# A change to a kernel

A Trainium2 kernel in Tile. Each change is traced through the code before it is run; then its result is given, and at the end why.

## The inputs

From the reference program:

~~~python
D_MODEL = 2048
BATCH = 1
SEQ = 512
DEPTH = 1
CHUNK = 64
MIX_WIDTH = D_MODEL
POOL_WIDTH = MIX_WIDTH // 2
POOL_WINDOWS = (2, 4, 8, 16)
POOL_GROUP = POOL_WIDTH // len(POOL_WINDOWS)
HGRN_WIDTH = MIX_WIDTH - POOL_WIDTH
HGRN_HEAD_DIM = 128
HGRN_HEADS = HGRN_WIDTH // HGRN_HEAD_DIM
IN_WIDTH = POOL_WIDTH + 4 * HGRN_WIDTH
D_FF = 4 * D_MODEL
EPS = 1e-6
kernel_name = "hybrid_pool_hgrn2_sandwich_block"
_drawn_inputs = setup_inputs
def setup_inputs(seed: int = 0) -> dict:
    key = jax.random.key(seed)
    ks = jax.random.split(key, 16)
    f32 = jnp.float32
    nrm = lambda k, s, sc: jax.random.normal(k, s, f32) * sc
    gain = lambda k, s: 1.0 + 0.05 * jax.random.normal(k, s, f32)
    return {
        "x": jax.random.normal(ks[0], (BATCH, SEQ, D_MODEL), f32),
        "w_in": nrm(ks[1], (DEPTH, D_MODEL, IN_WIDTH), D_MODEL ** -0.5),
        "pool_w": nrm(ks[2], (DEPTH, len(POOL_WINDOWS), POOL_GROUP, POOL_GROUP), POOL_GROUP ** -0.5),
        "pool_b": nrm(ks[3], (DEPTH, len(POOL_WINDOWS), POOL_GROUP), 0.02),
        "pool_scale": gain(ks[4], (DEPTH, POOL_WIDTH)),
        "lb_logits": nrm(ks[5], (DEPTH + 1, HGRN_WIDTH), 0.5),
        "hgrn_norm_w": gain(ks[6], (DEPTH, HGRN_WIDTH)),
        "w_out": nrm(ks[7], (DEPTH, MIX_WIDTH, D_MODEL), MIX_WIDTH ** -0.5),
        "norm_mix_pre": gain(ks[8], (DEPTH, D_MODEL)),
        "norm_mix_post": gain(ks[9], (DEPTH, D_MODEL)),
        "norm_mlp_pre": gain(ks[10], (DEPTH, D_MODEL)),
        "norm_mlp_post": gain(ks[11], (DEPTH, D_MODEL)),
        "w_mlp_in": nrm(ks[12], (DEPTH, D_MODEL, D_FF), D_MODEL ** -0.5),
        "w_mlp_out": nrm(ks[13], (DEPTH, D_FF, D_MODEL), D_FF ** -0.5),
    }
def setup_inputs(seed=0):
    import zlib
    import numpy as np
    out = dict(_drawn_inputs(seed))
    spreads = {}
    factors = {'pool_b': 5.34}
    for name, (base, spread) in spreads.items():
        noise = np.random.default_rng([zlib.crc32(name.encode()), seed]).standard_normal(out[name].shape)
        drawn = base * np.exp(spread * noise) if base else spread * noise
        out[name] = __import__('jax').numpy.asarray(drawn.astype(out[name].dtype))
    for name, factor in factors.items():
        out[name] = (out[name] * factor).astype(out[name].dtype)
    return out
~~~

## The kernel

This version passes the check below. Parts that the changes do not touch are left out, as marked.

~~~python
from contextlib import ExitStack
import concourse.bass as bass
import concourse.tile as tile
from concourse import mybir
from concourse.masks import make_identity
from concourse._compat import with_exitstack
F32 = mybir.dt.float32
F32R = mybir.dt.float32r
U32 = mybir.dt.uint32
AF = mybir.ActivationFunctionType
ALU = mybir.AluOpType
AX = mybir.AxisListType
PSUM = bass.MemoryType.PSUM
P = 128
T = 512
NT = T // P
D = 2048
DFF = 8192
HW = 1024
EPS = 1e-6
PAD = 16
LEVELS = (1, 2, 4, 8, 16, 32, 64)
# ... lines 23 to 30 left out
    pool_scale: bass.AP,
    lb_logits: bass.AP,
    hgrn_norm_w: bass.AP,
    w_out: bass.AP,
    norm_mix_pre: bass.AP,
    norm_mix_post: bass.AP,
    norm_mlp_pre: bass.AP,
    norm_mlp_post: bass.AP,
    w_mlp_in: bass.AP,
    w_mlp_out: bass.AP,
    x_t: bass.AP,
    vecs: bass.AP,
    out: bass.AP,
):
    nc = tc.nc
    ctx.enter_context(tc.manual_schedule())
    x2d = x[0]
    out2d = out[0]
    const = ctx.enter_context(tc.tile_pool(name="const", bufs=1))
    small = ctx.enter_context(tc.tile_pool(name="small", bufs=2))
    pairs = ctx.enter_context(tc.tile_pool(name="pairs", bufs=6))
    wraw = ctx.enter_context(tc.tile_pool(name="wraw", bufs=2))
    wspl = ctx.enter_context(tc.tile_pool(name="wspl", bufs=2))
    dram = ctx.enter_context(tc.tile_pool(name="dram", bufs=1, space=bass.MemoryType.DRAM))
    psg_pool = tc.tile_pool(name="psg", bufs=4, space=PSUM)
    psg = psg_pool.__enter__()
    pss_pool = tc.tile_pool(name="pss", bufs=4, space=PSUM)
    pss = pss_pool.__enter__()
    hg = tc.tile_pool(name="hg", bufs=1)
    hgp = hg.__enter__()
    late = {}
    def junk_tile(shape, name):
        if "tp2" in late:
            return late["tp2"].tile(shape, F32, tag="junk", bufs=1, name=name)
        return hgp.tile(shape, F32, tag="junk", bufs=2, name=name)
    x2_dram = dram.tile([T, D], F32, name="x2_dram")
    h1_dram = dram.tile([DFF // 512, 2, P, 4, 256], F32, name="h1_dram")
    ident = const.tile([P, P], F32, name="ident")
    make_identity(nc, ident)
    ones = const.tile([P, P], F32, name="ones")
    nc.gpsimd.memset(ones, 1.0)
    ones_r = hgp.tile([P, P], F32R, name="ones_r")
    nc.vector.tensor_copy(ones_r, ones)
    masks = {}
    for m in LEVELS[:-2]:
        nb = 64 // m
        mk = hgp.tile([P, nb, m], F32, name=f"mask{m}")
        nc.gpsimd.memset(mk, 1.0)
        nc.gpsimd.affine_select(out=mk, in_=mk, compare_op=ALU.is_ge, fill=0.0,
                                base=0, pattern=[[-2 * m, nb], [0, m]], channel_multiplier=1)
        nc.gpsimd.affine_select(out=mk, in_=mk, compare_op=ALU.is_ge, fill=0.0,
                                base=m - 1, pattern=[[2 * m, nb], [0, m]], channel_multiplier=-1)
        masks[m] = mk
    edge = {}
    for w in (2, 4, 8, 16):
        e = hgp.tile([P, w], F32, name=f"edge{w}")
        for c in range(w):
            nc.gpsimd.memset(e[:, c:c + 1], float(w) / float(c + 1))
        edge[w] = e
    voff = {"npre": 0, "mpre": 16, "hnw": 32, "pscale": 40, "lb0": 48, "lb1": 56, "pb": 64}
    vec = const.tile([P, 72], F32, name="vec")
    nc.sync.dma_start(vec, vecs)
    eps_t = const.tile([P, 1], F32, name="eps_t")
    nc.vector.memset(eps_t, EPS)
    warm = const.tile([P, 1], F32, name="warm")
    nc.scalar.activation(out=warm, in_=ones[:, 0:1], func=AF.Sqrt)
    def vcol(nm, i):
        return vec[:, voff[nm] + i:voff[nm] + i + 1]
    def vcols(nm, n):
        return vec[:, voff[nm]:voff[nm] + n]
    def rsqrt_tiny(dst, m_ap, n):
        s = small.tile([P, n], F32, name="rs_s")
        nc.scalar.activation(out=s, in_=m_ap, func=AF.Sqrt)
        nc.vector.reciprocal(out=dst, in_=s)
        t = small.tile([P, n], F32, name="rs_t")
        nc.vector.tensor_tensor(out=t, in0=dst, in1=dst, op=ALU.mult)
        nc.vector.tensor_tensor(out=t, in0=t, in1=m_ap, op=ALU.mult)
        nc.vector.tensor_scalar(out=t, in0=t, scalar1=-0.5, scalar2=1.5, op0=ALU.mult, op1=ALU.add)
        nc.vector.tensor_tensor(out=dst, in0=dst, in1=t, op=ALU.mult)
    def mean_eps(dst, ss, n):
        nc.vector.tensor_scalar(out=dst, in0=ss, scalar1=1.0 / n, scalar2=EPS, op0=ALU.mult, op1=ALU.add)
    def row_bcast(dst, col):
        dg = junk_tile([P, NT, P], "rb_dg")
        nc.vector.tensor_tensor(out=dg, in0=ident.unsqueeze(1).to_broadcast([P, NT, P]),
                                in1=col.unsqueeze(2).to_broadcast([P, NT, P]), op=ALU.mult)
        yield 2
        ps = pss.tile([P, T], F32, tag="s", name="rb_ps")
        nc.tensor.matmul(ps, ones, dg.rearrange("p a b -> p (a b)"), start=True, stop=True)
        nc.scalar.copy(out=dst, in_=ps)
    class Clock:
        def __init__(self):
            self.tasks = []
        def add(self, gen, wait=0):
            self.tasks.append([wait, gen])
        def tick(self):
            for tk in list(self.tasks):
                if tk[0] > 0:
                    tk[0] -= 1
                if tk[0] == 0:
                    try:
                        tk[0] = next(tk[1])
                    except StopIteration:
                        self.tasks.remove(tk)
        def drain(self):
            while self.tasks:
                self.tick()
# ... lines 137 to 141 left out
    def w_dma(pieces=1):
        g = w_dma_gen(pieces)
        if pieces > 1:
            return g
        next(g, None)
    def w_dma_gen(pieces):
# ... lines 148 to 154 left out
        raw = wraw.tile([P, 4, 512], F32, tag="raw", name=f"wr{i}")
# ... lines 156 to 161 left out
    def w_split_gen(pieces):
# ... lines 163 to 169 left out
        hi = wspl.tile([P, 4, 512], F32R, tag="hi", name=f"wh{i}")
        lo = wspl.tile([P, 4, 512], F32R, tag="lo", name=f"wl{i}")
        wtiles[i] = (hi, lo)
        n = 4 // pieces
        for k in range(0, 4, n):
            ks = slice(k, k + n)
            nc.scalar.copy(out=hi[:, ks, :], in_=raw[:, ks, :])
            nc.vector.tensor_tensor(out=lo[:, ks, :], in0=raw[:, ks, :], in1=hi[:, ks, :].bitcast(F32),
# ... lines 178 to 180 left out
    def w_split(pieces=2):
        for _ in w_split_gen(pieces):
            pass
    def new_pair(nm):
        t = pairs.tile([P, 2, 4, 512], F32R, tag="pp", name=nm)
        return t[:, 0], t[:, 1]
    unit_no = [0]
    def take_unit():
        i = unit_no[0]
        unit_no[0] += 1
        while wnext["split"] <= i:
            w_split()
            w_dma()
        return wtiles.pop(i)
    def first_block(banks, act, w, kt):
        (ah, al), (wh, wl) = act, w
        for oi, (l, r) in enumerate(((wh, ah), (wh, al), (wl, ah))):
            for j in range(4):
                nc.tensor.matmul(banks[j], l[:, kt, j * P:(j + 1) * P], r[:, kt, :], start=oi == 0, stop=False)
    def block(bank, act, w, j, w_stationary, first, last, kts=range(4)):
        (ah, al), (wh, wl) = act, w
        js = slice(j * P, (j + 1) * P)
        for kt in kts:
            if w_stationary:
# ... lines 205 to 209 left out
            for oi, (l, r) in enumerate(ops):
                nc.tensor.matmul(bank, l, r, start=first and kt == 0 and oi == 0,
                                 stop=last and kt == 3 and oi == 2)
    def new_banks(name):
        return [psg.tile([P, 512], F32, tag="g", name=f"{name}_{j}") for j in range(4)]
    def gemm_group(name, acts, w_stationary, evac, feeder=None, merge=0, during=None):
        banks = None
        n = len(acts)
        for ui in range(n - merge):
            act = acts[ui]
            if banks is None:
# ... lines 221 to 262 left out
            for j in range(4):
                block(banks[j], act, w, j, w_stationary, ui == 0, ui == n - 1)
                if feeder and ui == n - 1 and j < 3:
                    if j == 2:
                        next(nb, None)
                        for jj in range(3):
                            evac(jj, banks[jj])
# ... lines 270 to 273 left out
                if feeder and (ui, j) == (n - 2, 3):
                    nb = norm1()
                    next(nb)
                if j < 2:
                    next(sp, None)
                    if j == 1:
                        w_dma()
                clock.tick()
        if merge:
            ws = []
            for _ in range(merge):
                if wnext["split"] <= unit_no[0]:
                    w_split(4)
# ... lines 287 to 290 left out
            for j in range(4):
                for k in range(merge):
                    ui = n - merge + k
                    block(banks[j], acts[ui], ws[k], j, w_stationary, ui == 0, ui == n - 1)
                    if ui == n - 1:
# ... lines 296 to 308 left out
    NC = DFF // 512
    xT = [new_pair(f"xT{u}") for u in range(4)]
    ss_x = const.tile([P, NT, 2], F32, name="ss_x")
    rstd1 = const.tile([P, NT], F32, name="rstd1")
    rbc = const.tile([P, T], F32, name="rbc")
    xts = []
    for u in range(4):
        xt = hgp.tile([P, NT, 512], F32, tag=("Q", "K", "V", "ST")[u], name=f"xt{u}")
# ... lines 317 to 326 left out
    for k in range(2):
        xr = pairs.tile([P, 2, D], F32, tag="pp", name=f"xrow{k}")
        for t in range(2):
            x_rows.append(xr[:, t])
    def load_rows(*ts):
        for t in ts:
            nc.sync.dma_start(x_rows[t], x2d[t * P:(t + 1) * P, :])
    def keep_warm(n):
        ps = pss.tile([P, P], F32, tag="s", name="warm_ps")
        for _ in range(n):
            nc.tensor.matmul(ps, ident, ones, start=True, stop=True)
    keep_warm(10)
    def feed_x(u, kt):
        ph, pl = xT[u]
        src = xts[u][:, kt, :]
        gain = vcol("npre", u * 4 + kt)
        if (u, kt) == (0, 0):
            nc.vector.tensor_scalar(out=ph[:, kt, :], in0=src, scalar1=gain, scalar2=None, op0=ALU.mult)
        else:
            nc.scalar.activation(out=ph[:, kt, :], in_=src, func=AF.Copy, scale=gain)
        nc.vector.scalar_tensor_tensor(out=pl[:, kt, :], in0=src, scalar=gain, in1=ph[:, kt, :].bitcast(F32),
                                       op0=ALU.mult, op1=ALU.subtract)
    def norm1():
        for t in range(4):
            for h in range(2):
                half = x_rows[t][:, h * 1024:(h + 1) * 1024]
                nc.scalar.activation(out=half, in_=half, func=AF.Square, accum_out=ss_x[:, t, h:h + 1])
        ssr = small.tile([P, NT], F32, name="ssr")
        nc.vector.tensor_reduce(out=ssr, in_=ss_x, axis=AX.X, op=ALU.add)
        mean_eps(ssr, ssr, D)
        rsqrt_tiny(rstd1, ssr, NT)
        return row_bcast(rbc, rstd1)
    lbv = hgp.tile([P, 8], F32, name="lbv")
    nomlb = hgp.tile([P, 8], F32, name="nomlb")
    omlb = hgp.tile([P, 8], F32, name="omlb")
    def lower_bound_task():
        mx = small.tile([P, 8], F32, name="lb_mx")
        e0 = small.tile([P, 8], F32, name="lb_e0")
        e1 = small.tile([P, 8], F32, name="lb_e1")
        nc.vector.tensor_tensor(out=mx, in0=vcols("lb0", 8), in1=vcols("lb1", 8), op=ALU.max)
        nc.vector.tensor_tensor(out=e0, in0=vcols("lb0", 8), in1=mx, op=ALU.subtract)
        nc.vector.tensor_tensor(out=e1, in0=vcols("lb1", 8), in1=mx, op=ALU.subtract)
# ... lines 369 to 377 left out
    def pool_chunk(c, tags):
        st = {}
        UW = PAD + T
        def evac(j, bank):
            if j == 0:
                st["U"] = hgp.tile([P, 4, UW], F32, tag=tags[0], name=f"pu{c}")
                nc.gpsimd.memset(st["U"][:, :, 0:PAD], 0.0)
                st["pw"] = hgp.tile([P, 2, 2, 256], F32, tag="ST", name=f"pw{c}")
                nc.sync.dma_start(st["pw"], pool_w[0, 2 * c:2 * c + 2].rearrange("g (ct p) o -> p g ct o", p=P))
            nc.vector.tensor_tensor(out=st["U"][:, j, PAD:], in0=bank, in1=rbc, op=ALU.mult)
        def task():
            U = st["U"]
            A = hgp.tile([P, 4, UW], F32, tag=tags[1], name=f"pa{c}")
            B = hgp.tile([P, 4, UW], F32, tag=tags[2], name=f"pb{c}")
            def add(dst, src, sh, lo, sl):
                nc.vector.tensor_tensor(out=dst[:, sl, lo:], in0=src[:, sl, lo:], in1=src[:, sl, lo - sh:UW - sh],
                                        op=ALU.add)
            def diff(g, w, s):
                sl = slice(2 * g, 2 * g + 2)
                nc.vector.tensor_tensor(out=s[:, sl, PAD:PAD + w], in0=s[:, sl, PAD:PAD + w],
                                        in1=edge[w].unsqueeze(1).to_broadcast([P, 2, w]), op=ALU.mult)
                nc.vector.scalar_tensor_tensor(out=s[:, sl, PAD:], in0=s[:, sl, PAD:], scalar=1.0 / w,
                                               in1=U[:, sl, PAD:], op0=ALU.mult, op1=ALU.subtract)
            lo2, hi2 = slice(0, 2), slice(2, 4)
            pw = hgp.tile([P, 2, 2, 2, 256], F32R, tag="K", name=f"ps{c}")
            dh, dl = new_pair(f"pd{c}")
            nc.scalar.copy(out=pw[:, 0], in_=st["pw"])
            nc.vector.tensor_tensor(out=pw[:, 1], in0=st["pw"], in1=pw[:, 0].bitcast(F32), op=ALU.subtract)
            def split(g, sl, s):
                nc.scalar.copy(out=dh[:, sl], in_=s[:, sl, PAD:])
                nc.vector.tensor_tensor(out=dl[:, sl], in0=s[:, sl, PAD:], in1=dh[:, sl].bitcast(F32), op=ALU.subtract)
# ... lines 409 to 432 left out
            for g, (w, s) in enumerate(ws):
                for o in range(2):
                    ps = pss.tile([P, 512], F32, tag="s", name="pps")
                    for ct in range(2):
                        wh, wl = (pw[:, k, g, ct, o * P:(o + 1) * P] for k in range(2))
                        j = 2 * g + ct
                        nc.tensor.matmul(ps, wh, dh[:, j], start=ct == 0, stop=False)
                        nc.tensor.matmul(ps, wh, dl[:, j], start=False, stop=False)
                        nc.tensor.matmul(ps, wl, dh[:, j], start=False, stop=ct == 1)
                    j = 2 * g + o
                    y = U[:, j, PAD:]
                    nc.vector.tensor_scalar(out=y, in0=ps, scalar1=vcol("pb", 4 * c + j),
                                            scalar2=vcol("pscale", 4 * c + j), op0=ALU.add, op1=ALU.mult)
                    nc.scalar.copy(out=ph[:, j, :], in_=y)
                    nc.vector.tensor_tensor(out=pl[:, j, :], in0=y, in1=ph[:, j, :].bitcast(F32), op=ALU.subtract)
                    yield 1
        return evac, task
    class Hgrn:
        def __init__(self, c):
            self.c = c
        def evac_f(self, j, bank):
            if j == 0:
                self.F = hgp.tile([P, 4, T], F32, tag="F", name=f"F{self.c}")
            nc.vector.tensor_tensor(out=self.F[:, j, :], in0=bank, in1=rbc, op=ALU.mult)
        def gates(self):
            self.K = hgp.tile([P, 4, T], F32, tag="K", name=f"K{self.c}")
            for hp in range(2):
                hs = slice(2 * hp, 2 * hp + 2)
                nc.scalar.activation(out=self.F[:, hs], in_=self.F[:, hs], func=AF.Sigmoid)
                yield 1
                for h in (2 * hp, 2 * hp + 1):
                    hh = 4 * self.c + h
                    nc.vector.tensor_scalar(out=self.K[:, h, :], in0=self.F[:, h, :], scalar1=1.0,
                                            scalar2=nomlb[:, hh:hh + 1], op0=ALU.subtract, op1=ALU.mult)
                    nc.vector.tensor_scalar(out=self.F[:, h, :], in0=self.F[:, h, :], scalar1=omlb[:, hh:hh + 1],
                                            scalar2=lbv[:, hh:hh + 1], op0=ALU.mult, op1=ALU.add)
                yield 1
        def evac_q(self, j, bank):
            if j == 0:
                self.Q = hgp.tile([P, 4, T], F32, tag="Q", name=f"Q{self.c}")
            nc.vector.tensor_tensor(out=self.Q[:, j, :], in0=bank, in1=rbc, op=ALU.mult)
            if j == 0:
                clock.add(chain(self.scores, self.states), 0)
        def evac_v(self, t, bank):
            if t == 0:
                self.V = hgp.tile([P, NT, 512], F32, tag="V", name=f"V{self.c}")
            nc.scalar.activation(out=self.V[:, t, :], in_=bank, func=AF.Copy, scale=rstd1[:, t:t + 1])
        def evac_g(self, t, bank):
            if t == 0:
                self.G = hgp.tile([P, NT, 512], F32, tag="K", name=f"G{self.c}")
            nc.scalar.activation(out=self.G[:, t, :], in_=bank, func=AF.Sigmoid, scale=rstd1[:, t:t + 1])
        def scores(self):
            F, Q, K = self.F, self.Q, self.K
            self.ST = hgp.tile([P, 4, NT, P], F32, tag="ST", name=f"ST{self.c}")
            sc = hgp.tile([P, 2, 2, 512], F32R, tag="V", name=f"sc{self.c}")
            def col_products(i, a, b):
                pr = junk_tile([P, 512], "pr")
                nc.vector.tensor_tensor(out=pr.rearrange("p (h x) -> p h x", h=a.shape[1]), in0=a, in1=b, op=ALU.mult)
                nc.scalar.copy(out=sc[:, i, 0], in_=pr)
                nc.vector.tensor_tensor(out=sc[:, i, 1], in0=pr, in1=sc[:, i, 0].bitcast(F32), op=ALU.subtract)
            def col_sums(i):
                ps = pss.tile([P, 512], F32, tag="s", name="cps")
                nc.tensor.matmul(ps, ones_r, sc[:, i, 0], start=True, stop=False)
                nc.tensor.matmul(ps, ones_r, sc[:, i, 1], start=False, stop=True)
                return ps
            def diag(h):
                nc.vector.tensor_tensor(out=self.ST[:, h], in0=col_sums(h % 2).rearrange("p (w t) -> p w t", t=P),
                                        in1=ident.unsqueeze(1).to_broadcast([P, NT, P]), op=ALU.mult)
            def halves(x, hp, k):
                return x[:, 2 * hp:2 * hp + 2].rearrange("p h (b two) -> p h b two", two=2)[:, :, :, k]
            for h in range(4):
                col_products(h % 2, Q[:, h:h + 1], K[:, h:h + 1])
                nc.vector.tensor_tensor(out=Q[:, h], in0=Q[:, h], in1=F[:, h], op=ALU.mult)
                yield 2
                diag(h)
            for hp in range(2):
                col_products(hp, halves(Q, hp, 1), halves(K, hp, 0))
                self.decay(1, hp)
                yield 2
                self.merge(1, hp, col_sums(hp))
            for m in LEVELS[1:]:
                for hp in range(2):
                    self.level(m, hp)
                    yield 1
        def level(self, m, hp):
            nb = 64 // m
            hs = slice(2 * hp, 2 * hp + 2)
            Q, K = self.Q[:, hs], self.K[:, hs]
            ps = pss.tile([P, 2, NT, nb, m], F32, tag="s", name="lps")
            mb = m if m >= 32 else P
            for h in range(2):
                for w in range(NT):
                    for r in range(0, P, 2 * m if m >= 32 else P):
                        b0, b1 = (r // (2 * m), r // (2 * m) + 1) if m >= 32 else (0, nb)
                        rhs = Q[:, h, w * P:(w + 1) * P].rearrange("p (b two i) -> p b two i", two=2, i=m)
                        nc.tensor.matmul(ps[r:r + mb, h, w, b0:b1], K[:, h, w * P + r:w * P + r + mb],
                                         rhs[:, b0:b1, 1, :], start=True, stop=True)
            self.decay(m, hp)
            self.merge(m, hp, ps.rearrange("p h w b i -> p (h w b i)"))
        def decay(self, m, hp):
            hs = slice(2 * hp, 2 * hp + 2)
            NB = 2 * T // (2 * m)
            Qv, Kv, Fv = (x[:, hs].rearrange("p h (b two i) -> p (h b) two i", two=2, i=m)
                          for x in (self.Q, self.K, self.F))
            nc.vector.tensor_tensor(out=Qv[:, :, 1, :], in0=Qv[:, :, 1, :],
                                    in1=Fv[:, :, 0, m - 1:m].to_broadcast([P, NB, m]), op=ALU.mult)
            nc.vector.tensor_tensor(out=Kv[:, :, 0, :], in0=Kv[:, :, 0, :],
                                    in1=Fv[:, :, 1, m - 1:m].to_broadcast([P, NB, m]), op=ALU.mult)
            nc.vector.tensor_tensor(out=Fv[:, :, 1, m - 1:m], in0=Fv[:, :, 1, m - 1:m],
                                    in1=Fv[:, :, 0, m - 1:m], op=ALU.mult)
        def merge(self, m, hp, ps):
            nb = 64 // m
            dst = self.ST[:, 2 * hp:2 * hp + 2].rearrange("p h w (b two i) -> p (h w) b two i", two=2, i=m)
            src = ps.rearrange("p (x b i) -> p x b i", b=nb, i=m)
            if m >= 32:
                for b in range(nb):
                    r = slice(2 * m * b, 2 * m * b + m)
                    nc.scalar.copy(out=dst[r, :, b, 1, :], in_=src[r, :, b, :])
            else:
                mk = masks[m].bitcast(U32).unsqueeze(1).to_broadcast([P, 8, nb, m])
                nc.vector.copy_predicated(dst[:, :, :, 1, :], mk, src)
        def states(self):
            self.S = []
            kts = {}
            for h in range(5):
                if h < 4:
                    tp = pss.tile([P, NT, P], F32, tag="s", name="ktps")
                    for w in range(3):
                        nc.tensor.transpose(out=tp[:, w, :], in_=self.K[:, h, w * P:(w + 1) * P], identity=ident)
                    kts[h] = hgp.tile([P, 3, P], F32, tag="KT", bufs=2, name="kt")
                    nc.scalar.copy(out=kts[h], in_=tp[:, 0:3, :])
                if h:
                    g = h - 1
                    kv = pss.tile([P, NT, P], F32, tag="s", name="kvps")
                    for w in range(3):
                        nc.tensor.matmul(kv[:, w, :], kts[g][:, w, :], self.V[:, w, g * P:(g + 1) * P],
                                         start=True, stop=True)
                    S = hgp.tile([P, 3, P], F32, tag=f"S{g}", name=f"S{self.c}_{g}")
                    nc.vector.tensor_copy(S[:, 0, :], kv[:, 0, :])
                    for w in (1, 2):
                        nc.vector.scalar_tensor_tensor(out=S[:, w, :], in0=S[:, w - 1, :],
                                                       scalar=self.F[:, g, w * P + 127:w * P + 128],
                                                       in1=kv[:, w, :], op0=ALU.mult, op1=ALU.add)
                    self.S.append(S)
                yield 1
        def outputs(self):
            c = self.c
            ssh = small.tile([P, 4, NT], F32, name="ssh")
            for h in range(4):
                hs = slice(h * P, (h + 1) * P)
                po = pss.tile([P, NT, P], F32, tag="s", name="po")
                for w in range(NT):
                    nc.tensor.matmul(po[:, w, :], self.ST[:, h, w, :], self.V[:, w, hs], start=True, stop=w == 0)
                    if w:
                        nc.tensor.matmul(po[:, w, :], self.Q[:, h, w * P:(w + 1) * P], self.S[h][:, w - 1, :],
                                         start=False, stop=True)
                nc.vector.tensor_tensor(out=self.G[:, :, hs], in0=po, in1=self.G[:, :, hs], op=ALU.mult)
                sq = junk_tile([P, 512], "junk")
                nc.scalar.activation(out=sq.rearrange("p (w e) -> p w e", e=P), in_=self.G[:, :, hs], func=AF.Square)
                nc.vector.tensor_reduce(out=ssh[:, h, :], in_=sq.rearrange("p (w e) -> p w e", e=P),
                                        axis=AX.X, op=ALU.add)
                yield 1
            rh = small.tile([P, 4, NT], F32, name="rh")
# ... lines 596 to 600 left out
            for h in range(4):
                Gv = self.G[:, :, h * P:(h + 1) * P]
                nc.vector.tensor_tensor(out=Gv, in0=Gv, in1=rh[:, h, :].unsqueeze(2).to_broadcast([P, NT, P]),
                                        op=ALU.mult)
            yield 2
            for h in range(4):
                ps = pss.tile([P, 512], F32, tag="s", name="ops")
                for w in range(NT):
                    nc.tensor.transpose(out=ps[:, w * P:(w + 1) * P], in_=self.G[:, w, h * P:(h + 1) * P],
                                        identity=ident)
                g = vcol("hnw", 4 * c + h)
                nc.scalar.activation(out=ph[:, h, :], in_=ps, func=AF.Copy, scale=g)
                nc.vector.scalar_tensor_tensor(out=pl[:, h, :], in0=ps, scalar=g, in1=ph[:, h, :].bitcast(F32),
                                               op0=ALU.mult, op1=ALU.subtract)
                yield 1
# ... lines 616 to 624 left out
    def chain(*gens):
        for g in gens:
            yield from g()
# ... lines 628 to 641 left out
        def __len__(self):
            return 4
        def __getitem__(self, i):
            return mixp[self.order[i]]
    ss_m = const.tile([P, NT, 4], F32, name="ss_m")
    X, YZ, HI, LO, A = {}, {}, {}, {}, {}
    def late_pools():
        clock.drain()
        hg.__exit__(None, None, None)
        yp = ctx.enter_context(tc.tile_pool(name="yp", bufs=2))
        tp2 = ctx.enter_context(tc.tile_pool(name="tp2", bufs=3))
        late["tp2"], late["yp"] = tp2, yp
        ys = [yp.tile([P, 2, D], F32, tag="Y", name=f"Y{k}") for k in range(2)]
        late["Y"] = [ys[t // 2][:, t % 2, :] for t in range(NT)]
        YZ[0] = tp2.tile([P, 4, 512], F32, tag="big", bufs=1, name="YZ0")
        late["wpost"] = [tp2.tile([P, 1024], F32, tag="tmp", bufs=4, name=f"wpost{h}") for h in range(2)]
        for h, wp in enumerate(late["wpost"]):
            nc.gpsimd.dma_start(wp, norm_mix_post[0:1, h * 1024:(h + 1) * 1024].broadcast_to([P, 1024]))
            nc.scalar.mul(wp, wp, -0.5)
    def row_rstd(t):
        ss = small.tile([P, 1], F32, name="sst")
        m = small.tile([P, 1], F32, name="msq")
        y = small.tile([P, 1], F32, name="rt_y")
        r = small.tile([P, 1], F32, name="rt")
        nc.vector.tensor_reduce(out=ss, in_=ss_m[:, t, :], axis=AX.X, op=ALU.add)
        nc.scalar.activation(out=y, in_=ss, func=AF.Sqrt, scale=1.0 / D, bias=eps_t)
        mean_eps(m, ss, D)
        nc.vector.reciprocal(out=y, in_=y)
        nc.vector.scalar_tensor_tensor(out=r, in0=y, scalar=m, in1=y, op0=ALU.mult, op1=ALU.mult)
        nc.vector.scalar_tensor_tensor(out=r, in0=r, scalar=3.0, in1=y, op0=ALU.subtract, op1=ALU.mult)
        return r
    ss2 = const.tile([P, NT, 4], F32, name="ss2")
    rstd2 = const.tile([P, NT], F32, name="rstd2")
    def residual_task(t):
        Y = late["Y"]
        rt = row_rstd(t)
        for u in range(4):
            us = slice(u * 512, (u + 1) * 512)
            yv = Y[t][:, us]
            nc.vector.scalar_tensor_tensor(out=yv, in0=yv, scalar=rt, in1=late["xr", t][:, us],
                                           op0=ALU.mult, op1=ALU.add)
            if t >= 2 and u == 1:
                yield 1
        nc.gpsimd.dma_start((out2d if t < 2 else x2_dram)[t * P:(t + 1) * P, :], Y[t])
        if t < 1:
            yield 3
            row_square(t)
    def row_square(t, us=range(4)):
        for u in us:
            junk = junk_tile([P, 512], "junk")
            nc.scalar.activation(out=junk, in_=late["Y"][t][:, u * 512:(u + 1) * 512], func=AF.Square,
                                 accum_out=ss2[:, t, u:u + 1])
    def norm2_task():
# ... lines 695 to 700 left out
        ssr = small.tile([P, NT], F32, name="ssr")
        nc.vector.tensor_reduce(out=ssr, in_=ss2, axis=AX.X, op=ALU.add)
        mean_eps(ssr, ssr, D)
        rsqrt_tiny(rstd2, ssr, NT)
        yield from row_bcast(rbc, rstd2)
        late["rbc2"] = True
    def load_xr(i):
        xr = pairs.tile([P, 2, D], F32, tag="pp", name=f"xr{i}")
        for k in range(2):
            t = 2 * i + k
            nc.gpsimd.dma_start(xr[:, k], x2d[t * P:(t + 1) * P, :])
            late["xr", t] = xr[:, k]
    def evac_mix(n):
        def f(t, bank):
            if n == 0 and t == 0:
                late_pools()
            yv = late["Y"][t][:, n * 512:(n + 1) * 512]
            junk = junk_tile([P, 512], "junk")
            nc.scalar.activation(out=junk, in_=bank, func=AF.Square, accum_out=ss_m[:, t, n:n + 1])
            nc.vector.tensor_tensor(out=yv, in0=bank, in1=late["wpost"][n // 2][:, n % 2 * 512:n % 2 * 512 + 512],
                                    op=ALU.mult)
            if n == 3:
                clock.add(residual_task(t), (0, 0, 4, 3)[t])
        return f
    NP = DFF // 1024
    ORDER = (1, 2, 5, 3, 6, 7, 4)
# ... lines 727 to 735 left out
    def w_block(g, a, b, q):
        if g < NP:
            return w_mlp_in[2 * (a - 1) + q, 2 * g + b - 1]
        return w_mlp_out[2 * (g - NP) + a - 1, 2 * q + b - 1]
    def load_x(x):
        if x < 4 * NP:
            nc.sync.dma_start(X[x % 3], w_block(x // 2, 1, 1, x % 2))
    def load_yz(n):
        if n < len(yz_blocks):
            nc.sync.dma_start(YZ[n % 2], w_block(*yz_blocks[n]))
    def split_gen(k):
# ... lines 747 to 751 left out
        for h in range(2):
            ks = slice(2 * h, 2 * h + 2)
            nc.scalar.copy(out=hi[:, ks, :], in_=raw[:, ks, :])
            nc.vector.tensor_tensor(out=lo[:, ks, :], in0=raw[:, ks, :], in1=hi[:, ks, :].bitcast(F32),
# ... lines 756 to 759 left out
        if more:
            nc.gpsimd.dma_start(raw, w_block(g, *more, q), accum_op=ALU.add)
        elif i == 4:
            load_x(x + 3)
        else:
            load_yz(n + 2)
    def w_split_all(k):
        for _ in split_gen(k):
            pass
    def begin_x(x):
        X[x] = wraw.tile([P, 4, 512], F32, tag="raw", name=f"X{x}")
        load_x(x)
    def new_act(i, pool=None, tag="pp"):
        A[i] = (pool or pairs).tile([P, 2, 8, 256], F32R, tag=tag, name=f"a{i}")
    def split_in(i, q, src, neg=False):
        a = A[i][:, :, 4 * q:4 * q + 4]
        if neg:
            nc.scalar.activation(out=a[:, 0], in_=src, func=AF.Copy, scale=-1.0)
            nc.vector.scalar_tensor_tensor(out=a[:, 1], in0=src, scalar=-1.0, in1=a[:, 0].bitcast(F32),
                                           op0=ALU.mult, op1=ALU.subtract)
        else:
            nc.scalar.copy(out=a[:, 0], in_=src)
            nc.vector.tensor_tensor(out=a[:, 1], in0=src, in1=a[:, 0].bitcast(F32), op=ALU.subtract)
    def to_sum(dst, src, op):
        nc.vector.tensor_tensor(out=dst, in0=dst, in1=src, op=op)
    RM = {}
    def raw_in(tp, kh, q):
        if (tp, kh) == (2, 2):
            if q not in RM:
                RM[q] = tp2.tile([P, 4, 256], F32, tag="tmp", bufs=4, name=f"A22{q}")
            return RM[q]
        return RM[tp, kh][:, 4 * q:4 * q + 4]
    def feed_in(tp, u, engine):
        dst = raw_in(tp, 1 + u // 2, u % 2)
        for k2 in range(2):
            ps = pss.tile([P, 2, 256], F32, tag="s", name="fps")
            for k in range(2):
                c = u * 512 + (2 * k2 + k) * P
                for t in range(2):
                    nc.tensor.transpose(out=ps[:, k, t * P:(t + 1) * P],
                                        in_=late["Y"][2 * tp - 2 + t][:, c:c + P], identity=ident)
            g0 = u * 4 + 2 * k2
            if engine == "act":
                for k in range(2):
                    nc.scalar.activation(out=dst[:, 2 * k2 + k], in_=ps[:, k], func=AF.Copy,
                                         scale=vcol("mpre", g0 + k))
            else:
                gain = vec[:, voff["mpre"] + g0:voff["mpre"] + g0 + 2].unsqueeze(2).to_broadcast([P, 2, 256])
                nc.vector.tensor_tensor(out=dst[:, 2 * k2:2 * k2 + 2], in0=ps, in1=gain, op=ALU.mult)
    def during_mix(j, k):
        if (j, k) == (0, 0):
            load_yz(0)
        elif (j, k) == (2, 1):
# ... lines 813 to 815 left out
            yx = pairs.tile([P, 2, 2048], F32, tag="pp", name="YX")
            X[2], YZ[1] = (yx[:, h].rearrange("p (a b) -> p a b", a=4) for h in range(2))
            ru = pairs.tile([P, 2, 8, 256], F32, tag="pp", name="RU")
# ... lines 819 to 825 left out
        elif (j, k) == (3, 0):
            HI[0] = wspl.tile([P, 4, 512], F32R, tag="hi", name="mh0")
            LO[0] = wspl.tile([P, 4, 512], F32R, tag="lo", name="ml0")
            w_split_all(0)
    behind["dma"] = [lambda: begin_x(0), lambda: begin_x(1)]
    for n in range(4):
# ... lines 832 to 834 left out
        last = n == 3
        gemm_group(f"om{n}", MixActs(), False, evac_mix(n), merge=2 if last else 0,
                   during=during_mix if last else None)
    tp2, yp = late["tp2"], late["yp"]
    HI[1] = wspl.tile([P, 4, 512], F32R, tag="hi", name="mh1")
    LO[1] = wspl.tile([P, 4, 512], F32R, tag="lo", name="ml1")
    ps_in = [psg.tile([P, 512], F32, tag="g", name=f"mi{k}") for k in range(4)]
    PA, PG = ps_in[0:2], ps_in[2:4]
    def spl(i, q, tp, kh, neg=False):
        return lambda: split_in(i, q, raw_in(tp, kh, q), neg)
    def acc(dst, src, op, q):
        return lambda: to_sum(raw_in(*dst, q), raw_in(*src, q), op)
    def s7(q):
        return acc((1, 1), (2, 1), ALU.subtract, q)
    def s1(q):
        return acc((2, 1), (2, 2), ALU.subtract, q)
    def s2(q):
        return acc((2, 2), (1, 1), ALU.add, q)
    def s3(q):
        return acc((1, 2), (2, 2), ALU.subtract, q)
    def feed_step(tp, u, engine):
        return lambda: feed_in(tp, u, engine)
    tmp = {}
    def new_tmp(i):
        tmp[i] = tp2.tile([P, 4, 256], F32, tag="tmp", bufs=4, name=f"t{i}")
    def new_pm():
        PM.extend(pss.tile([P, 512], F32, tag="s", name=f"pm{h}") for h in range(2))
    def keep_pm():
        new_tmp("next")
        for h in range(2):
            nc.scalar.copy(out=tmp["next"][:, 2 * h:2 * h + 2], in_=PM[h].rearrange("p (a b) -> p a b", a=2))
    PM = []
    plan = {
# ... lines 868 to 876 left out
        8: ([s3(1), spl(3, 1, 1, 2)], []),
        9: ([lambda: new_act(6, yp, "Y"), spl(6, 0, 2, 2, True)], []),
        10: ([spl(6, 1, 2, 2, True)], [keep_pm]),
        11: ([lambda: new_act(7), spl(7, 0, 1, 1)], []),
        12: ([spl(7, 1, 1, 1)], []),
        13: ([lambda: load_x(2)], []),
    }
    def products_in(k, hook):
# ... lines 885 to 887 left out
        first = i in (1, 2, 5) and q == 0
        mk = [(m, kt) for m in range(4) for kt in range(4)]
        if k >= n_first:
            runs = ((0, 0), (0, 1), (1, 0), (1, 1)) if first else ((0, 0), (0, 1), (1, 1), (1, 0))
            for n, (h, part) in enumerate(runs):
                for m, kt in mk[8 * h:8 * h + 8]:
                    r = a[:, :, 4 * q + kt]
                    ms = slice(m * P, (m + 1) * P)
                    o = main[h][:, m % 2].rearrange("p (a b) -> p a b", a=2)
                    if part == 0:
                        nc.tensor.matmul(o, hi[:, kt, ms], r, start=first and kt == 0,
                                         stop=q == 1 and kt == 3 and not first, skip_group_check=True)
                    else:
                        nc.tensor.matmul(o[:, 0], lo[:, kt, ms], r[:, 0], start=False, stop=q == 1 and kt == 3,
                                         skip_group_check=True)
                hook(n)
            return
        if k == 0:
            mk.sort(key=lambda x: x[1])
        for n, (m, kt) in enumerate(mk):
            r = a[:, :, 4 * q + kt]
            ms = slice(m * P, (m + 1) * P)
            st, sp = first and kt == 0, q == 1 and kt == 3
            o = main[m // 2][:, (m % 2) * 256:(m % 2) * 256 + 256]
            for oi, (l, x) in enumerate(((hi, 0), (hi, 1), (lo, 0))):
                nc.tensor.matmul(o, l[:, kt, ms], r[:, x], start=st and oi == 0 and m % 2 == 0,
                                 stop=sp and oi == 2, skip_group_check=True)
            if n % 4 == 3:
                hook(n // 4)
    def finish_in(i, tp, c):
        t = tmp[i]
        rb = rbc[:, (tp - 1) * 256:tp * 256].unsqueeze(1).to_broadcast([P, 4, 256])
        nc.vector.scalar_tensor_tensor(out=t, in0=t, scalar=0.0, in1=rb, op0=ALU.max, op1=ALU.mult)
        yield
        nc.scalar.activation(out=t, in_=t, func=AF.Square)
        nc.gpsimd.dma_start(h1_dram[c, tp - 1], t)
    def run_ends():
        for e in list(ends):
            if next(e, "end") == "end":
                ends.remove(e)
# ... lines 928 to 932 left out
        def half(banks, s_):
            if s_ is None:
                return banks[h].rearrange("p (a b) -> p a b", a=2)
            return banks[h][:, :, s_ * 256:(s_ + 1) * 256]
        def add(j, banks, sign=ALU.add, parts=(0, 1)):
            t = tmp[j][:, 2 * h:2 * h + 2]
            for s_ in (parts if wide else (None,)):
                nc.vector.tensor_tensor(out=t, in0=t, in1=half(banks, s_), op=sign)
        def take(j, banks):
            nc.scalar.copy(out=tmp[j][:, 2 * h:2 * h + 2], in_=half(banks, 0 if wide else None))
            if wide:
                add(j, banks, parts=(1,))
# ... lines 945 to 980 left out
    M = {}
    n_in = 14 * NP
    last_in = n_in - 14
    def begin_out(d):
        if d == 1:
            M["r"] = pairs.tile([P, 2, 2, 4, 256], F32, tag="pp", name="r")
            load_r(0)
        elif d == 3:
            M["12"] = pairs.tile([P, 2, 2, 4, 256], F32R, tag="pp", name="o12")
            AO[1], AO[2] = M["12"][:, 0], M["12"][:, 1]
        elif d == 5:
            t = pairs.tile([P, 2, 2, 4, 256], F32R, tag="pp", name="o53")
            AO[5], AO[3] = t[:, 0], t[:, 1]
        elif d == 7:
            M["y1"] = yp.tile([P, 2, D], F32, tag="Y", name="YT1")
        elif d == 9:
            M["y2"] = yp.tile([P, 2, D], F32, tag="Y", name="YT2")
        elif d == 11:
            t = pairs.tile([P, 2, 2, 4, 256], F32R, tag="pp", name="o67")
            AO[6], AO[7] = t[:, 0], t[:, 1]
        elif d == 13:
            t = pairs.tile([P, 2, 2, 4, 256], F32R, tag="pp", name="o4")
            AO[4] = t[:, 0]
    AO = {}
    def load_r(p):
        if p < NP:
            for h in range(2):
                nc.sync.dma_start(M["r"][:, h].rearrange("p a j t -> p a (j t)"),
                                  h1_dram[2 * p + h].rearrange("a p j t -> p a (j t)"))
    def r_block(tp, kh):
        return M["r"][:, kh - 1, tp - 1]
    def split_a(i, src):
        a = AO[i]
        nc.scalar.copy(out=a[:, 0], in_=src)
        nc.vector.tensor_tensor(out=a[:, 1], in0=src, in1=a[:, 0].bitcast(F32), op=ALU.subtract)
    SO = {}
    def sum_a(dst, a, b, op):
        if dst not in SO:
            SO[dst] = tp2.tile([P, 4, 256], F32, tag="tmp", bufs=4, name=f"S{dst}")
        nc.vector.tensor_tensor(out=SO[dst], in0=a if a is not None else SO[1 - dst],
                                in1=b if b is not None else SO[1 - dst], op=op)
    def act_steps(p):
        return [
# ... lines 1024 to 1036 left out
    for p in range(NP):
        for n, (i, free, f) in enumerate(act_steps(p)):
            pend.append((p, i, f, n_in + 14 * p + max(free - 14, -8 + n)))
    ready = set()
    def run_pend(k, most=2):
        for _ in range(most):
            if pend and pend[0][3] <= k:
                p, i, f, _at = pend.pop(0)
                f()
                if i:
                    ready.add((p, i))
    for k in range(n_in):
        g = slots[k][0]
        before, amid = plan.get(k, ([], []))
        def hook(n):
            if n == 0:
                if "rbc2" in late:
                    run_ends()
            if n == 1:
                evac_in(k, 0)
                for f in amid:
                    f()
# ... lines 1059 to 1067 left out
        if k == n_first - 1:
# ... lines 1069 to 1071 left out
            psm_pool = tc.tile_pool(name="psm", bufs=1, space=PSUM, reuse_waits="tile")
            psm = psm_pool.__enter__()
            ps_in = [psm.tile([P, 2, 512], F32, name=f"ps{q}") for q in range(4)]
            PA, PG = ps_in[2:4], ps_in[0:2]
# ... lines 1076 to 1078 left out
    pso = ctx.enter_context(tc.tile_pool(name="pso", bufs=1, space=PSUM, reuse_waits="tile"))
    al = [pso.tile([P, 2, 512], F32, name="al0")] + [[pso.tile([P, 512], F32, name=f"al1{h}") for h in range(2)]]
    ga = [pso.tile([P, 2, 512], F32, name=f"ga{q}") for q in range(2)]
    def products(k):
# ... lines 1083 to 1088 left out
        for h, kt in hk:
            ts = slice(h * P, (h + 1) * P)
            for oi, (l, r) in enumerate(((0, hi), (0, lo), (1, hi))):
                nc.tensor.matmul(bank[h] if type(bank) is list else bank[:, h, :], a[:, l, kt, ts], r[:, kt, :],
                                 start=i in (1, 2, 5) and kt == 0 and oi == 0,
                                 stop=kt == 3 and oi == 2, skip_group_check=True)
    TARGET = {1: (1, 1, 1), 2: (1, 1, 1), 5: (2, 2, 1), 3: (1, 2, 1), 6: (1, 2, -1), 7: (2, 2, -1), 4: (2, 1, 1)}
    FIRST, LAST = (1, 5, 3, 4), (2, 6, 7, 4)
    def y_rows(t):
        return M["y1" if t < 2 else "y2"][:, t % 2]
    def evac_out(k):
# ... lines 1100 to 1102 left out
        n = 2 * q + b - 1
        cs = slice(n * 512, (n + 1) * 512)
        yv = M["y1" if tp == 1 else "y2"][:, :, cs]
        final = g == 2 * NP - 1 and i in LAST
        end = k == len(slots) - 1
        op = ALU.add if sign > 0 else ALU.subtract
        for hs in [slice(h, h + 1) for h in range(2)] if type(bank) is list else [slice(0, 2)]:
            src = bank[hs.start].unsqueeze(1) if type(bank) is list else bank
            if g == NP and i in FIRST:
                nc.scalar.copy(out=yv[:, hs], in_=src)
                continue
            nc.vector.tensor_tensor(out=yv[:, hs], in0=yv[:, hs], in1=src, op=op)
            if not final:
                continue
            def rest(hs=hs):
                for h in range(hs.start, hs.stop):
                    t = 2 * tp - 2 + h
                    junk = junk_tile([P, 512], "junk")
                    nc.scalar.activation(out=junk, in_=yv[:, h], func=AF.Square, accum_out=ss_m[:, t, n:n + 1])
                yw = M["yw", n][:, hs] if ("yw", n) in M and tp == 2 else yv[:, hs]
                wp = M["wpost"][:, cs].unsqueeze(1).to_broadcast([P, hs.stop - hs.start, 512])
                nc.vector.tensor_tensor(out=yw, in0=yv[:, hs], in1=wp, op=ALU.mult)
            if end:
                rest()
                for f in finish_steps(2 + hs.start):
                    f()
            else:
                later.append(rest)
    later = []
    def finish_steps(t):
        rt = []
        y = y_rows(t)
        rows = slice(t * P, (t + 1) * P)
        def part(c0, c1, engine):
            src = M["yw", c0 // 512][:, t % 2] if t >= 2 and c1 - c0 == 512 and ("yw", c0 // 512) in M else y[:, c0:c1]
            if engine == "act":
                nc.scalar.activation(out=y[:, c0:c1], in_=src, func=AF.Copy, scale=rt[0])
            else:
                nc.vector.scalar_tensor_tensor(out=y[:, c0:c1], in0=src, scalar=rt[0], in1=M["xs", t][:, c0:c1],
                                               op0=ALU.mult, op1=ALU.add)
        def store(c0, c1):
            if t < 2:
                nc.gpsimd.dma_start(out2d[rows, c0:c1], y[:, c0:c1], accum_op=ALU.add)
            else:
                (nc.sync if c0 != 1024 else nc.scalar).dma_start(out2d[rows, c0:c1], y[:, c0:c1])
        def step(*parts):
            def f():
                if not rt:
                    rt.append(row_rstd(t))
                for c0, c1, engine in parts:
                    part(c0, c1, engine)
                store(parts[0][0], parts[-1][1])
            return f
# ... lines 1156 to 1158 left out
    def load_xs(t, tl):
        M["xs", t] = tl
        nc.sync.dma_start(tl, x2_dram[t * P:(t + 1) * P, :])
    def flat(tl):
        return tl.rearrange("p a b c -> p (a b c)")
    base = len(slots) - 14
    steps = []
    for k in range(n_in, len(slots)):
# ... lines 1167 to 1180 left out
        elif d == 4:
# ... lines 1182 to 1184 left out
            for n in (0, 2):
                M["yw", n] = tp2.tile([P, 2, 512], F32, tag="tmp", bufs=4, name=f"yw{n}")
# ... lines 1187 to 1193 left out
_INS = ['x', 'w_in', 'pool_w', 'pool_b', 'pool_scale', 'lb_logits', 'hgrn_norm_w', 'w_out',
        'norm_mix_pre', 'norm_mix_post', 'norm_mlp_pre', 'norm_mlp_post', 'w_mlp_in', 'w_mlp_out']
def kernel(**inputs):
# ... lines 1197 to 1201 left out
    for name in _INS:
# ... lines 1203 to 1208 left out
        args.append(nc.dram_tensor(f"in_{name}", a.shape, mybir.dt.from_np(a.dtype), kind="ExternalInput").ap())
# ... lines 1210 to 1212 left out
    for name, a in (("x_t", x_t), ("vecs", np.ascontiguousarray(np.concatenate(cols).T))):
        arrays[f"in_{name}"] = a
        args.append(nc.dram_tensor(f"in_{name}", a.shape, mybir.dt.from_np(a.dtype), kind="ExternalInput").ap())
    args.append(nc.dram_tensor("out_0", (1, T, D), F32, kind="ExternalOutput").ap())
# ... lines 1217 to 1221 left out
~~~

## The check

Each version is built for the chip and then run in the instruction-level simulator with its race detector on. The run must end, and the outputs must be finite and agree with the reference within bounds. A version can fail by a data race, a semaphore race, a deadlock, NaN or inf, wrong values, a read of memory that it has not written, or a refusal by the build. The simulator fills memory that was never written with NaN and refuses most reads of bytes that still belong to an earlier tile. Tile gives a tile its slot at its first write; tiles of one tag take their slots in the order in which the code first writes them, while other ready work may be reordered; a deadlock over slots is found when the kernel is built.

## Change 1, to the kernel above

~~~diff
--- before.py
+++ after.py
@@ -74,13 +74,17 @@
     masks = {}
     for m in LEVELS[:-2]:
         nb = 64 // m
-        mk = hgp.tile([P, nb, m], F32, name=f"mask{m}")
+        mk = hgp.tile([P, nb, m], F32, tag="mask1" if m == 1 else "mask_all", name=f"mask{m}")
         nc.gpsimd.memset(mk, 1.0)
         nc.gpsimd.affine_select(out=mk, in_=mk, compare_op=ALU.is_ge, fill=0.0,
                                 base=0, pattern=[[-2 * m, nb], [0, m]], channel_multiplier=1)
         nc.gpsimd.affine_select(out=mk, in_=mk, compare_op=ALU.is_ge, fill=0.0,
                                 base=m - 1, pattern=[[2 * m, nb], [0, m]], channel_multiplier=-1)
         masks[m] = mk
+        if m > 1:
+            masks[m] = hgp.tile([P, 16 // m, m], F32, name=f"qmask{m}")
+            for r in range(0, P, 32):
+                nc.gpsimd.tensor_copy(masks[m][r:r + 32], mk[r:r + 32, r // (2 * m):(r + 32) // (2 * m)])
     edge = {}
     for w in (2, 4, 8, 16):
         e = hgp.tile([P, w], F32, name=f"edge{w}")
@@ -484,6 +488,8 @@
         def scores(self):
             F, Q, K = self.F, self.Q, self.K
             self.ST = hgp.tile([P, 4, NT, P], F32, tag="ST", name=f"ST{self.c}")
+            self.near = hgp.tile([P, 4, NT, 32], F32, tag="near", name=f"near{self.c}")
+            nc.gpsimd.memset(self.near, 0.0)
             sc = hgp.tile([P, 2, 2, 512], F32R, tag="V", name=f"sc{self.c}")
             def col_products(i, a, b):
                 pr = junk_tile([P, 512], "pr")
@@ -514,21 +520,37 @@
                 for hp in range(2):
                     self.level(m, hp)
                     yield 1
+                if m == 16:
+                    self.add_near()
         def level(self, m, hp):
-            nb = 64 // m
+            nb = max(16 // m, 1) if m <= 16 else 64 // m
             hs = slice(2 * hp, 2 * hp + 2)
             Q, K = self.Q[:, hs], self.K[:, hs]
             ps = pss.tile([P, 2, NT, nb, m], F32, tag="s", name="lps")
-            mb = m if m >= 32 else P
+            mb = max(m, 32)
             for h in range(2):
                 for w in range(NT):
-                    for r in range(0, P, 2 * m if m >= 32 else P):
-                        b0, b1 = (r // (2 * m), r // (2 * m) + 1) if m >= 32 else (0, nb)
-                        rhs = Q[:, h, w * P:(w + 1) * P].rearrange("p (b two i) -> p b two i", two=2, i=m)
-                        nc.tensor.matmul(ps[r:r + mb, h, w, b0:b1], K[:, h, w * P + r:w * P + r + mb],
-                                         rhs[:, b0:b1, 1, :], start=True, stop=True)
+                    rhs = Q[:, h, w * P:(w + 1) * P].rearrange("p (b two i) -> p b two i", two=2, i=m)
+                    for r in range(0, P, max(2 * m, 32)):
+                        b0 = r // (2 * m)
+                        b1 = b0 + max(16 // m, 1)
+                        o = ps[r:r + mb, h, w] if m <= 16 else ps[r:r + mb, h, w, b0:b1]
+                        nc.tensor.matmul(o, K[:, h, w * P + r:w * P + r + mb], rhs[:, b0:b1, 1, :],
+                                         start=True, stop=True)
             self.decay(m, hp)
-            self.merge(m, hp, ps.rearrange("p h w b i -> p (h w b i)"))
+            if m <= 16:
+                dst = self.near[:, hs].rearrange("p h w (b two i) -> p (h w) b two i", two=2, i=m)
+                nc.vector.copy_predicated(dst[:, :, :, 1, :],
+                                          masks[m].bitcast(U32).unsqueeze(1).to_broadcast([P, 8, nb, m]),
+                                          ps.rearrange("p h w b i -> p (h w) b i"))
+            else:
+                self.merge(m, hp, ps.rearrange("p h w b i -> p (h w b i)"))
+        def add_near(self):
+            for r in range(0, P, 32):
+                rs = slice(r, r + 32)
+                dst = self.ST[rs, :, :, rs].rearrange("p h w t -> p (h w) t")
+                nc.gpsimd.tensor_tensor(out=dst, in0=dst, in1=self.near[rs].rearrange("p h w t -> p (h w) t"),
+                                        op=ALU.add)
         def decay(self, m, hp):
             hs = slice(2 * hp, 2 * hp + 2)
             NB = 2 * T // (2 * m)
~~~

### Trace

1. The hunks in order.
- Masks: the full `mk` for m=2..16 moves to the one-slot tag `mask_all`. New `qmask{m}` tiles `[P, 16//m, m]` are filled by GpSimd copies, one quadrant at a time.
- `scores`: new tile `near` `[P,4,NT,32]`, zeroed on GpSimd.
- `add_near()` is called after level 16.
- `level`: for m≤16, `nb` becomes 16//m, and the matmuls take 32 columns each and write `ps[r:r+32]` (pool `pss`, tag `s`). `copy_predicated` now writes into `near`.
- `add_near`: GpSimd adds `near` into the diagonal 32×32 blocks of `ST`.

2. Mask meaning. The two `affine_select` calls keep `p - 2mb >= 0` and `m-1 + 2mb - p >= 0`, so `mk[p,b,:]` is 1 for 2mb ≤ p ≤ 2mb+m−1. The copy takes blocks r/(2m) to (r+32)/(2m).
- m=2: r=0 gives 0:8, r=32 gives 8:16, r=96 gives 24:32 of 32. Eight blocks, equal to 16//2.
- m=16: r=96 gives 3:4 of 4, one block.

Source and destination use the same partitions `r:r+32`, starting at 0, 32, 64, 96. All four quadrants of `qmask` are written.

3. Does the copy read stale `mk` on GpSimd? The Trainium skill, "GPSIMD Engine Reference", says consecutive Pool instructions are no barrier between Q7 cores. The copy is a tracked read of tile `mk` after its writes, so Tile orders it.

4. Can `mask_all` deadlock? The pool has bufs=1. `mask2` is released after its four copies, which need only the new `qmask2` slot. `mask4` then takes the slot, and so on to `mask16`. `masks[m]` is rebound to `qmask` for m>1, so no later reader holds the shared slot. `masks[1]` keeps tag `mask1` and is still read by `merge(1, ...)` with nb=64. No cycle forms.

5. SBUF in `hg`, per partition. Before: five masks of 256 B, 1280 B. After: 256 + 256 + 4×64 = 768 B. `near` adds 4·4·32·4 = 2048 B. The net growth is 1536 B. The total cannot be formed, since several allocations are in omitted lines. The growth is small, and a no-space refusal stays a possibility only.

6. Level matmuls for m≤16. The step is `max(2*m, 32)` = 32, so r = 0, 32, 64, 96 and mb=32.
- m=2, r=32: b0=8, b1=16. `rhs[:, 8:16, 1, :]` covers tokens 34,35,38,39,…,62,63, which is 16 columns. `ps[32:64,h,w]` is `[32,8,2]`, also 16.
- m=8, r=96: b0=6, b1=8 of 8 blocks, 16 columns.
- m=16, r=96: b0=3, b1=4.

`K[:, h, w*P+r : w*P+r+32]` ends at 512 for w=3, r=96, in bounds. The contraction still spans 128 partitions; only the column tile changes. The Trainium skill, "TensorE: Matmul & The Clock Gate", allows outputs starting at 0/32/64/96 and measures a 4×4 packing, so 96 is a listed position. Its remark about a quadrant-3 fault sits in the `xbus_sel` table, a field it places on trn1 matmuls. This is the first matmul output in the kernel that starts at partition 96, so some build risk remains.

7. PSUM bits and coverage. `ps` is 2·4·16 = 128 fp32, within one bank. Every matmul has `start=True, stop=True` and overwrites its columns, and nothing accumulates. Clearing bits over the bank's quadrant leaves earlier data intact. All matmuls share row tile 0, and the four outputs sit in different quadrants. All 128 partitions × 128 columns are written before `copy_predicated` reads them, so no unwritten PSUM is read.

8. Levels 32 and 64 are compared with the old code. m=32: nb=2, mb=32, step 64, r=0,64, b0=0,1, b1=b0+max(0,1). m=64: nb=1, mb=64, r=0, b=0:1. These are the old values, and `merge` receives the same view.

9. `copy_predicated` into `near`. `near[:, hs]` has free strides h=128, w=32, so `(h w)` merges. 32 = b·2·m gives b=16//m=nb. Destination, mask and source are all `[P,8,nb,m]` and start at partition 0, with one PSUM input. For key p in quadrant r, local block b' is global block r/(2m)+b', matching step 2. Local column b'·2m+m+i maps to token r+that. For a pair with key s before query t, only the level of the highest differing bit has s in a first half and t in the second half of one block, so levels write disjoint elements. The rest stays at the memset 0.

10. Is `ST` zero where `near` is added? `diag(h)` writes all of `ST[:, h]` as column sums times `ident`: the diagonal value on the diagonal, zero elsewhere. `merge(1)` writes pairs (2b, 2b+1). `near` is nonzero only for pairs whose highest differing bit is 2 to 16, where `ST` holds zero. On the diagonal and level-1 pairs `near` is zero. The sum equals the old predicated copy. Pairs of levels ≤16 always lie in the diagonal 32×32 block, so nothing is lost.

11. `add_near` operands. `ST[rs,:,:,rs]` has strides h=512, w=128, which merge to 16 rows of 32. `near[rs]` gives `[32,16,32]`. Both are SBUF and start at the same partition r, on GpSimd, with no PSUM operand. It runs once, after both `hp` trips of m=16. The later merges write ST[0:32, …, 32:64], ST[64:96, …, 96:128] and ST[0:64, …, 64:128], outside the diagonal blocks. `outputs` reads `ST` later under Tile's tracking; its call site is left out.

12. Slot `near` across chunks. There is one slot. The chunk 0 tile is released after `add_near`, and the chunk 1 memset comes in a later `scores`. That `scores` already reuses `ST`, `V`, `Q` and `K` slots and so follows chunk 0. The GpSimd queue carries the `pu` memset and later DMA issues. `add_near` waits only on VectorE work written before it in code order, which needs nothing queued after it on GpSimd. The calling lines are left out. `manual_schedule` stays unchanged.

13. Order of `decay` and the matmuls. The matmuls read `Q` and `K` before `decay(m, hp)` rewrites them, in the same sequence of lines, and Tile holds the write behind those reads.

14. Weighing. No fault is certain on any schedule, and the values match the old computation. The remaining risks are a refusal for space from 1536 B of growth and a refusal of the output at partition 96. The riskiest new access is the add into `ST`, closed by the full write in `diag` and by `nc.gpsimd.memset(self.near, 0.0)`. The version is expected to pass.

Verdict before the run: it passes the check (chance of passing: 72 in 100).

### Result

The version passed the check. It also gave the right result on a Trainium2 chip.

## Why change 1 passed

A near version read memory that it had not written, or went out of bounds:

~~~text
RuntimeError: Attempt to read data for psum tensor lps_1247 (id: 29) accessed memory that's potentially conflicting with
  - cps_1128 (line 494, id: 25)
~~~

From that version to this one (the hunks that bear on the fault; 2 others are left out):

~~~diff
--- before.py
+++ after.py
@@ -485,4 +489,6 @@
             F, Q, K = self.F, self.Q, self.K
             self.ST = hgp.tile([P, 4, NT, P], F32, tag="ST", name=f"ST{self.c}")
+            self.near = hgp.tile([P, 4, NT, 32], F32, tag="near", name=f"near{self.c}")
+            nc.gpsimd.memset(self.near, 0.0)
             sc = hgp.tile([P, 2, 2, 512], F32R, tag="V", name=f"sc{self.c}")
             def col_products(i, a, b):
@@ -515,6 +521,8 @@
                     self.level(m, hp)
                     yield 1
+                if m == 16:
+                    self.add_near()
         def level(self, m, hp):
-            nb = 64 // m
+            nb = max(16 // m, 1) if m <= 16 else 64 // m
             hs = slice(2 * hp, 2 * hp + 2)
             Q, K = self.Q[:, hs], self.K[:, hs]
@@ -525,9 +533,23 @@
                     rhs = Q[:, h, w * P:(w + 1) * P].rearrange("p (b two i) -> p b two i", two=2, i=m)
                     for r in range(0, P, max(2 * m, 32)):
-                        bs = slice(r // (2 * m), r // (2 * m) + max(1, 16 // m))
-                        nc.tensor.matmul(ps[r:r + mb, h, w, bs], K[:, h, w * P + r:w * P + r + mb],
-                                         rhs[:, bs, 1, :], start=True, stop=True)
+                        b0 = r // (2 * m)
+                        b1 = b0 + max(16 // m, 1)
+                        o = ps[r:r + mb, h, w] if m <= 16 else ps[r:r + mb, h, w, b0:b1]
+                        nc.tensor.matmul(o, K[:, h, w * P + r:w * P + r + mb], rhs[:, b0:b1, 1, :],
+                                         start=True, stop=True)
             self.decay(m, hp)
-            self.merge(m, hp, ps.rearrange("p h w b i -> p (h w b i)"))
+            if m <= 16:
+                dst = self.near[:, hs].rearrange("p h w (b two i) -> p (h w) b two i", two=2, i=m)
+                nc.vector.copy_predicated(dst[:, :, :, 1, :],
+                                          masks[m].bitcast(U32).unsqueeze(1).to_broadcast([P, 8, nb, m]),
+                                          ps.rearrange("p h w b i -> p (h w) b i"))
+            else:
+                self.merge(m, hp, ps.rearrange("p h w b i -> p (h w b i)"))
+        def add_near(self):
+            for r in range(0, P, 32):
+                rs = slice(r, r + 32)
+                dst = self.ST[rs, :, :, rs].rearrange("p h w t -> p (h w) t")
+                nc.gpsimd.tensor_tensor(out=dst, in0=dst, in1=self.near[rs].rearrange("p h w t -> p (h w) t"),
+                                        op=ALU.add)
         def decay(self, m, hp):
             hs = slice(2 * hp, 2 * hp + 2)
~~~

The weakest place is the PSUM read in `level` for m≤16, now that each matmul fills one 32-partition quadrant. The check refuses most reads of bytes still belonging to an earlier tile, that of `copy_predicated` included, so every byte that `copy_predicated` takes as source must be written under `lps`, including elements its mask drops.

The near version kept `nb = 64 // m`, a tile of 2·4·64 = 512 columns, and wrote `ps[r:r + mb, h, w, bs]`. At m=2, quadrant r=32 got blocks 8:16 of 32, 16 of 64 columns per `(h, w)`. `self.merge` then read the whole tile, three quarters of it unwritten and last owned by a `cps` tile of tag `s`. The message names that pair: `lps_1247` and `cps_1128`. The original kernel escaped through `mb = P` and blocks `(0, nb)`, which wrote everything.

This version closes it with `nb = max(16 // m, 1) if m <= 16` and `o = ps[r:r + mb, h, w]`. The tile is 2·4·16 = 128 columns and r = 0, 32, 64, 96 write all of it. `self.near`, zeroed by the memset, takes the packed result, and `add_near` adds it into `ST`.

The near version's mask would likely discard the stale elements on a chip; not run.

The trace in hindsight. Step 7 decided it: 128 partitions by 2·4·16 = 128 columns are written before `copy_predicated` reads them, the exact point the near version missed. Steps 9 and 10 closed the values. The build and the chip run settle two doubts: the 1536 B of growth fits (step 5), and a matmul output starting at partition 96 is accepted (step 6). Step 5 could not total SBUF, and steps 11 and 12 rested on left-out call sites for the order of `outputs` and of the second `scores`; the pass shows no deadlock over `near`.

To carry over. When a matmul is narrowed to per-quadrant outputs, check that the PSUM view read next is written in full for every partition and column, even where a predicated copy masks elements off; the check refuses the read regardless of the mask.
